# A change to a kernel

A Trainium2 kernel in Tile. Each change is traced through the code before it is run; then its result is given, and at the end why.

## The inputs

From the reference program:

~~~python
D_MODEL = 1024
BATCH = 1
SEQ = 256
DEPTH = 2
CTX_LEN = 256
GRID_W = 64
N_EVEN = (DEPTH + 1) // 2
N_ODD = DEPTH // 2
RMS_EPS = 1e-6
ADA_STD = 0.5 * D_MODEL ** -0.5
A_HEADS = 4
A_DK = 128
A_DV = 128
A_CHUNK = 64
A_WIDTH = A_HEADS * A_DV
B_GROUPS = 4
B_CH = 128
B_CHUNK = 128
B_WIDTH = B_GROUPS * B_CH
MIX_WIDTH = A_WIDTH + B_WIDTH
EVEN_IN = 3 * A_HEADS * A_DK + 2 * A_WIDTH + 2 * B_WIDTH
C_HEADS = 8
C_NOPE = 128
C_ROPE = 64
C_V = 128
C_QRANK = 384
C_KVRANK = 256
C_IN = C_QRANK + C_KVRANK + C_ROPE
Q_BLOCK = 128
ROPE_THETA = 10000.0
ATTN_SCALE = (C_NOPE + C_ROPE) ** -0.5
M_GROUPS = 4
M_PER_GROUP = 8
M_EXPERTS = M_GROUPS * M_PER_GROUP
M_TOPK = 2
M_FF = 512
M_ROWS = 256
kernel_name = 'hybrid_hgrn2_gmlp_mla_hmoe_dit'
_drawn_inputs = setup_inputs
def setup_inputs(seed: int = 0) -> dict:
    key = jax.random.key(seed)
    ks = iter(jax.random.split(key, 32))
    nrm = lambda shape, s: jax.random.normal(next(ks), shape, jnp.float32) * s
    gain = lambda shape: 1.0 + nrm(shape, 0.01)
    D = D_MODEL
    return {
        'x': nrm((BATCH, SEQ, D), 1.0),
        'c': nrm((BATCH, D), 1.0),
        'ctx': nrm((BATCH, CTX_LEN, D), 1.0),
        'c_ctx': nrm((D,), 1.0),
        'ada_w': nrm((DEPTH, D, 6 * D), ADA_STD),
        'ada_b': nrm((DEPTH, 6 * D), 0.01),
        'norm_mix_g': gain((DEPTH, D)),
        'norm_ffn_g': gain((DEPTH, D)),
        'ev_w_in': nrm((N_EVEN, D, EVEN_IN), D ** -0.5),
        'ev_lb_logits': nrm((N_EVEN + 1, A_HEADS * A_DK), 0.1),
        'ev_onorm_g': gain((N_EVEN, A_DV)),
        'ev_sgu_g': gain((N_EVEN, B_WIDTH)),
        'ev_w_s': nrm((N_EVEN, B_GROUPS, B_CHUNK, B_CHUNK), B_CHUNK ** -0.5),
        'ev_b_s': 1.0 + nrm((N_EVEN, B_GROUPS, B_CHUNK), 0.01),
        'ev_w_out': nrm((N_EVEN, MIX_WIDTH, D), MIX_WIDTH ** -0.5),
        'od_w_in': nrm((N_ODD, D, C_IN), D ** -0.5),
        'od_q_norm_g': gain((N_ODD, C_QRANK)),
        'od_w_uq': nrm((N_ODD, C_QRANK, C_HEADS * (C_NOPE + C_ROPE)), C_QRANK ** -0.5),
        'od_kv_norm_g': gain((N_ODD, C_KVRANK)),
        'od_w_ukv': nrm((N_ODD, C_KVRANK, C_HEADS * (C_NOPE + C_V)), C_KVRANK ** -0.5),
        'od_w_out': nrm((N_ODD, C_HEADS * C_V, D), (C_HEADS * C_V) ** -0.5),
        'moe_w_r1': nrm((DEPTH, D, M_GROUPS), D ** -0.5),
        'moe_b_r1': nrm((DEPTH, M_GROUPS), 0.01),
        'moe_w_r2': nrm((DEPTH, M_GROUPS, D, M_PER_GROUP), D ** -0.5),
        'moe_b_r2': nrm((DEPTH, M_GROUPS, M_PER_GROUP), 0.01),
        'moe_w_gu': nrm((DEPTH, M_EXPERTS, D, 2 * M_FF), D ** -0.5),
        'moe_w_dn': nrm((DEPTH, M_EXPERTS, M_FF, D), M_FF ** -0.5),
        'final_g': gain((D,)),
    }
def setup_inputs(seed=0):
    import zlib
    import numpy as np
    out = dict(_drawn_inputs(seed))
    spreads = {}
    factors = {'ctx': 2.858,
     'ada_b': 3.233,
     'norm_mix_g': 6.736,
     'norm_ffn_g': 5.628,
     'ev_lb_logits': 3.142,
     'ev_onorm_g': 8.0,
     'ev_sgu_g': 8.0,
     'ev_b_s': 8.0,
     'od_q_norm_g': 22.312,
     'od_kv_norm_g': 37.821,
     'moe_b_r1': 7.78,
     'moe_b_r2': 8.0,
     'final_g': 38.539}
    for name, (base, spread) in spreads.items():
        noise = np.random.default_rng([zlib.crc32(name.encode()), seed]).standard_normal(out[name].shape)
        drawn = base * np.exp(spread * noise) if base else spread * noise
        out[name] = __import__('jax').numpy.asarray(drawn.astype(out[name].dtype))
    for name, factor in factors.items():
        out[name] = (out[name] * factor).astype(out[name].dtype)
    return out
~~~

## The kernel

This version passes the check below. Parts that the changes do not touch are left out, as marked.

~~~python
from contextlib import ExitStack
import concourse.bass as bass
import concourse.tile as tile
from concourse import mybir
F32 = mybir.dt.float32
BF = mybir.dt.bfloat16
F32R = mybir.dt.float32r
I32 = mybir.dt.int32
AF = mybir.ActivationFunctionType
OP = mybir.AluOpType
AX = mybir.AxisListType
PSUM = bass.MemoryType.PSUM
DRAM = bass.MemoryType.DRAM
D = 1024
EPS = 1e-6
KC = 8
NE = 32
CAP = 64
GC = 2.0 * 0.7978845608028654 * 0.044715
def body(ctx, tc, I, out, dbg=None, stop=None):
    nc = tc.nc
    dbg = dbg or {}
    def open_wxa(l, n):
        wst = ExitStack()
        return wst, [wst.enter_context(tc.tile_pool(name=f"wxa{l}", bufs=n, side="right", reuse_waits="tile"))] * n
    consts = ctx.enter_context(tc.tile_pool(name="consts", bufs=1))
    wpa = ctx.enter_context(tc.tile_pool(name="wpa", bufs=2))
    wpb = ctx.enter_context(tc.tile_pool(name="wpb", bufs=2))
    dram = ctx.enter_context(tc.tile_pool(name="dram", bufs=1, space=DRAM))
    sm = ctx.enter_context(tc.tile_pool(name="sm", bufs=2))
    mm = nc.tensor.matmul
    tp = nc.tensor.transpose
    act = nc.scalar.activation
    V = nc.vector
    def dump(name, t):
        if name in dbg:
            nc.gpsimd.dma_start(dbg[name], t)
    nc.scalar.preload_act_table_set("natural_log_exp_and_others")
    crow = sm.tile([40, 128], F32, name="crow", bufs=1)
    for i, (src, n) in enumerate(((I["c"][0], 8), (I["c_ctx"], 8), (I["norm_mix_g"][0], 8), (I["ada_b"][0, 0:2 * D], 16))):
        nc.sync.dma_start(crow[8 * i:8 * i + n, :], src.rearrange("(k p) -> k p", p=128))
    xc = consts.tile([128, 4, D], F32, name="xc")
    for t in range(4):
        src = I["x"][0] if t < 2 else I["ctx"][0]
        nc.sync.dma_start(xc[:, t, :], src[(t % 2) * 128:(t % 2 + 1) * 128, :])
    jp = consts.tile([128, 128], F32, name="jp")
    nc.gpsimd.iota(jp, pattern=[[1, 128]], base=0, channel_multiplier=-1, allow_small_or_imprecise_dtypes=True)
    iota64 = consts.tile([128, CAP], F32, name="iota64")
    nc.gpsimd.iota(iota64, pattern=[[1, CAP]], base=0, channel_multiplier=0, allow_small_or_imprecise_dtypes=True)
    ident = consts.tile([128, 128], F32, name="ident")
    V.tensor_scalar(ident, jp, 0.0, None, op0=OP.is_equal)
    before = consts.tile([128, 128], BF, name="before")
    V.tensor_scalar(before, jp, 0.0, None, op0=OP.is_gt)
    ones = consts.tile([128, 128], BF, name="ones")
    V.memset(ones, 1.0)
    class Ps:
        def __init__(self, st, name, nacc, nbt, nad=0):
            self.pool = st.enter_context(tc.tile_pool(name=name, bufs=1, space=PSUM, reuse_waits="tile"))
            self.n = {"mm": nacc, "bt": nbt, "ad": nad}
        def __call__(self, tag, shape=(128, 512)):
            return self.pool.tile(list(shape), F32, name=tag, bufs=self.n[tag])
    def sigmoid_of(e, bound=True):
        if bound:
            V.tensor_scalar(e, e, 1.0e19, None, op0=OP.min)
        act(e, e, AF.Ln, bias=1.0)
        act(e, e, AF.Exp, scale=-1.0)
    def rsqrt(ss, n, inv):
        v = sm.tile([128, 8], F32, name="rs_v", bufs=4)[:, :n]
        y = sm.tile([128, 8], F32, name="rs_y", bufs=6)[:, :n]
        a = sm.tile([128, 8], F32, name="rs_a", bufs=4)[:, :n]
        V.tensor_scalar(v, ss, inv, EPS, op0=OP.mult, op1=OP.add)
        act(y, v, AF.Ln)
        act(y, y, AF.Exp, scale=-0.5)
        V.tensor_tensor(a, y, y, op=OP.mult)
        V.tensor_tensor(a, a, v, op=OP.mult)
        V.tensor_scalar(a, a, -0.5, 1.5, op0=OP.mult, op1=OP.add)
        V.tensor_tensor(y, y, a, op=OP.mult)
        return y
    def rstd_of(t, width, inv):
        ss = sm.tile([128, 1], F32, name="ss", bufs=4)
        junk = sm.tile([128, D], BF, name="junk", bufs=1)[:, :width]
        act(junk, t, AF.Square, accum_out=ss)
        return rsqrt(ss, 1, inv)
    def split(src, H, L):
        act(H, src, AF.Copy)
        V.tensor_tensor(L, src, H, op=OP.subtract)
    def mm3(out, lh, ll, rh, rl, start, stop):
        mm(out, lh, rh, start=start, stop=False, skip_group_check=True)
        mm(out, lh, rl, start=False, stop=False, skip_group_check=True)
        mm(out, ll, rh, start=False, stop=stop, skip_group_check=True)
    def bcast_row(pool, src, n, name, **kw):
        t = pool.tile([128, n], F32, name=name, **kw)
        nc.gpsimd.dma_start(t, bass.AP(tensor=src.tensor, offset=src.offset, ap=[[0, 128], [1, n]]))
        return t
    class Router:
        def __init__(self, l, NT, rs, cp, Q):
            self.l, self.NT, self.cp, self.Q = l, NT, cp, Q
            self.hs = [None] * NT
            wr = self.wr = cp.tile([128, KC, 36], F32, name="wr")
# ... lines 100 to 102 left out
            br = self.br = cp.tile([128, 36], F32, name="br")
# ... lines 104 to 108 left out
            self.io8 = cp.tile([128, 8], F32, name="io8")
            iota(self.io8, [[1, 8]], 0, 0)
            self.thr = cp.tile([128, 8], F32, name="thr")
            iota(self.thr, [[128, 8]], CAP, 0)
            self.cm = rs.tile([128, NT, 32], F32, name="cm")
            self.wsel = rs.tile([128, NT, 32], F32, name="wsel")
            self.nb = rs.tile([128, 32], F32, name="nb")
            self.nx = rs.tile([128, 1], I32, name="nx")
            self.lg = cp.tile([128, NT, 36], F32, name="lg")
        def tile(self, t, hs, A, S):
            cp, Q = self.cp, self.Q
            h2 = cp.tile([128, D], F32, name="h2", bufs=2)
            V.scalar_tensor_tensor(h2, xc[:, t, :], rstd_of(xc[:, t, :], D, 1.0 / D), A, op0=OP.mult, op1=OP.mult)
            V.tensor_tensor(h2, h2, S, op=OP.add)
            if t == 0:
                dump(f"h2_{self.l}", h2)
            h2T = cp.tile([128, KC, 128], F32, name="h2T", bufs=2)
            hv = h2.rearrange("t (p k) -> t k p", k=KC)
            for kk in range(2):
                p = Q("bt", (128, 4, 128))
                for k in range(4):
                    tp(p[:, k, :], hv[:, kk * 4 + k, :], ident)
                act(h2T[:, kk * 4:kk * 4 + 4, :], p, AF.Copy)
            pl = Q("bt")
            for k in range(KC):
                mm(pl[:, 0:36], h2T[:, k, :], self.wr[:, k, :], start=k == 0, stop=k == KC - 1)
            V.tensor_tensor(self.lg[:, t, :], pl[:, 0:36], self.br, op=OP.add)
            self.hs[t] = hs
            split(h2, hs[:, 0, :], hs[:, 1, :])
        def finish(self):
            NT, cp, Q, lg, l = self.NT, self.cp, self.Q, self.lg, self.l
            def small(shape, name, dt=F32):
                return cp.tile([128, NT] + shape, dt, name=name)
            def first_hot(x, m, n, name):
                q = small([n], name)
                V.tensor_tensor(q, x, m[:, :, None].to_broadcast([128, NT, n]), op=OP.is_equal)
                V.scalar_tensor_tensor(q, q, -16.0, self.io8[:, None, 0:n].to_broadcast([128, NT, n]),
                                       op0=OP.mult, op1=OP.add)
                mn = small([], name + "m")
                V.tensor_reduce(mn, q, axis=AX.X, op=OP.min)
                V.tensor_tensor(q, q, mn[:, :, None].to_broadcast([128, NT, n]), op=OP.is_equal)
                return q
            dump(f"lg{l}", lg)
# ... lines 152 to 156 left out
            V.tensor_tensor(pr, lg[:, :, 4:36].rearrange("p t (g e) -> p t g e", g=4),
                            gh[:, :, :, None].to_broadcast([128, NT, 4, 8]), op=OP.mult)
            l2 = small([8], "l2")
            V.tensor_reduce(l2, pr.rearrange("p t g e -> p t e g"), axis=AX.X, op=OP.add)
# ... lines 161 to 169 left out
            M = small([4, 8], "M")
            for t in range(NT):
                V.tensor_tensor(E2[:, t], gh[:, t, :, None].to_broadcast([128, 4, 8]),
                                h2h[:, t, None, :].to_broadcast([128, 4, 8]), op=OP.mult)
                V.tensor_tensor(M[:, t], gh[:, t, :, None].to_broadcast([128, 4, 8]),
                                h1[:, t, None, :].to_broadcast([128, 4, 8]), op=OP.mult)
            M = M.rearrange("p t g e -> p t (g e)")
            E2 = E2.rearrange("p t g e -> p t (g e)")
# ... lines 178 to 181 left out
            V.tensor_copy(Mb, M)
            prk = Q("bt", (128, 5, 32))
            for t in range(NT):
                mm(prk[:, t, :], before, Mb[:, t, :], start=t == 0, stop=t == 0, skip_group_check=True)
                for u in range(t):
                    mm(prk[:, t, :], ones, Mb[:, u, :], start=False, stop=u == t - 1, skip_group_check=True)
            for u in range(NT):
                mm(prk[:, 4, :], ones, Mb[:, u, :], start=False, stop=u == NT - 1, skip_group_check=True)
            cm = self.cm
            V.scalar_tensor_tensor(cm, prk[:, 0:NT, :], 1.0, M, op0=OP.add, op1=OP.mult)
            V.tensor_scalar(cm, cm, -1.0, None, op0=OP.add)
            dump(f"cm{l}", cm)
            nbm = cp.tile([128, 32, 8], F32, name="nbm")
            V.tensor_copy(nbm, prk[:, 4, :, None].to_broadcast([128, 32, 8]))
            V.tensor_tensor(nbm, nbm, self.thr[:, None, :].to_broadcast([128, 32, 8]), op=OP.is_gt)
            V.tensor_reduce(self.nb, nbm, axis=AX.X, op=OP.add)
            nxf = cp.tile([128, 1], F32, name="nxf")
            V.tensor_reduce(nxf, self.nb, axis=AX.X, op=OP.add)
            V.tensor_copy(self.nx, nxf)
            ge = small([4], "gex")
            V.tensor_tensor(ge, l1, gm[:, :, None].to_broadcast([128, NT, 4]), op=OP.subtract)
            act(ge, ge, AF.Exp)
            gs = small([], "gs")
# ... lines 205 to 214 left out
            V.tensor_tensor(m2, gs, m2, op=OP.mult)
            V.tensor_tensor(E1, E1, gs[:, :, None].to_broadcast([128, NT, 32]), op=OP.mult)
            V.tensor_tensor(E2, E2, m2[:, :, None].to_broadcast([128, NT, 32]), op=OP.mult)
            V.tensor_tensor(self.wsel, E1, E2, op=OP.add)
    def load(src, pool):
        r = []
        for i in range(2):
            w = pool.tile([128, 4, src.shape[1]], F32, name="w")
            nc.sync.dma_start(w, src[i * 512:(i + 1) * 512, :].rearrange("(k p) n -> p k n", p=128))
            r.append(w)
        return r
    mod = dram.tile([2, 6, 2, D], F32, name="mod")
    def even_layer(HL, main):
        pst = ExitStack()
        P = Ps(pst, "ps0", 4, 3, 1)
        W_in, W_out = I["ev_w_in"][0], I["ev_w_out"][0]
        with ExitStack() as st:
            ep = st.enter_context(tc.tile_pool(name="early", bufs=1))
            mp = st.enter_context(tc.tile_pool(name="mix0", bufs=1))
            cst = ep.tile([128, KC, 32], F32, name="cst")
            V.memset(cst, 0.0)
            pc = P("bt")
            tp(pc[:, 0:40], crow, ident[0:40, 0:40])
            ce = ep.tile([128, 40], F32, name="ce")
            act(ce[:, 0:16], pc[:, 0:16], AF.Exp, scale=-1.0)
# ... lines 240 to 242 left out
            V.tensor_copy(ce[:, 16:40], pc[:, 16:40])
            gmix, bcol = ce[:, 16:24], ce[:, 24:40]
            sbi = ep.tile([24, 24, 2], F32, name="sbi")
            nc.gpsimd.iota(sbi, pattern=[[1, 24], [0, 2]], base=0, channel_multiplier=-1,
                           allow_small_or_imprecise_dtypes=True)
            V.tensor_scalar(sbi, sbi, 0.0, None, op0=OP.is_equal)
            blk = ep.tile([128, 128], F32, name="blk")
# ... lines 250 to 253 left out
            for nm, op in (("inc0", OP.is_ge), ("inc1", OP.is_le), ("sfx0", OP.is_lt), ("sfx1", OP.is_gt)):
                tri[nm] = ep.tile([128, 128], F32, name=nm)
                V.scalar_tensor_tensor(tri[nm], jp, 0.0, blk, op0=op, op1=OP.mult)
            adab = ep.tile([24, 512], F32, name="adab")
            nc.gpsimd.dma_start(adab, I["ada_b"].rearrange("l (c n) -> (l c) n", n=512))
            gain = ep.tile([128, 3, 2, 128], F32, name="gain")
            V.memset(gain, 0.0)
            gains = {(1, 1): 0, (0, 4): 1, (1, 4): 2}
            for (l, g), i in gains.items():
                src = I["norm_mix_g" if g == 1 else "norm_ffn_g"][l]
                for j in range(4):
                    nc.gpsimd.dma_start(gain[32 * j:32 * j + 2, i], bass.AP(tensor=src.tensor, offset=src.offset + j * 128,
                                                                            ap=[[0, 2], [512, 2], [1, 128]]))
            def ada_load(l, c, pool):
                return load(I["ada_w"][l][:, c * 512:(c + 1) * 512], pool)
            def ada_chunk(l, c, w, cols=None):
                g, half = divmod(c, 2)
                pa = P("ad")
                for k in range(KC):
                    for j in range(4):
                        mm(pa[32 * j:32 * j + 32, 0:128], cst[:, k, :], w[k // 4][:, k % 4, j * 128:(j + 1) * 128],
                           start=k == 0, stop=cols is not None and k == KC - 1, skip_group_check=True)
                r = ep.tile([128, 128], F32, name="ada_r", bufs=2)
                if cols is not None:
                    act(r, pa[:, 0:128], AF.Copy)
                    tp(cols[:, c, :], r, ident)
                    return
                for j in range(4):
                    mm(pa[32 * j:32 * j + 2, 0:128], sbi[:, l * 12 + c, :], adab[:, j * 128:(j + 1) * 128],
                       start=False, stop=True, skip_group_check=True)
                if (l, g) in gains:
                    V.scalar_tensor_tensor(r, pa[:, 0:128], 1.0, gain[:, gains[l, g], half], op0=OP.add, op1=OP.mult)
                else:
                    act(r, pa[:, 0:128], AF.Copy)
                for j in range(4):
                    nc.gpsimd.dma_start(mod[l, g, :, half * 512 + j * 128:half * 512 + (j + 1) * 128],
                                        r[32 * j:32 * j + 2, :])
            hH = [HL.tile([128, KC, 256], F32R, name=f"hH{c}") for c in range(2)]
            hL = [HL.tile([128, KC, 256], F32R, name=f"hL{c}") for c in range(2)]
            rst = ExitStack()
            rp = rst.enter_context(tc.tile_pool(name="raw", bufs=5, side="right", reuse_waits="tile"))
            first = [ada_load(0, c, rp if c < 2 else (wpb, rp)[c == 3]) for c in range(4)]
            ahead = [load(W_in[:, 2048:2560], wpa)]
            raws = [mp.tile([128, 4, 512], F32, name=n) for n in ("sg", "catO")]
            raw = [raws[k // 4][:, k % 4, :] for k in range(KC)]
            dg = rp.tile([128, 4, 128], F32, name="diag", bufs=1)
            for t in range(4):
                V.tensor_scalar(dg[:, t, :], ident, rstd_of(xc[:, t, :], D, 1.0 / D), None, op0=OP.mult)
            for k in range(KC):
# ... lines 303 to 306 left out
                if k % 2:
                    act(raw[k], p, AF.Copy)
                else:
                    V.tensor_copy(raw[k], p)
            pcol = P("mm", (128, 4, 128))
            for c in range(4):
                ada_chunk(0, c, first[c], pcol)
            cols = ep.tile([128, 2, 2, 4, 2], F32, name="cols")
            pv_ = pcol.rearrange("p (g h) (b x) -> p g h b x", g=2, x=32)
            for g in range(2):
                for hf in range(2):
                    V.tensor_tensor(cols[:, g, hf], pv_[:, g, hf, :, 0:2],
                                    bcol[:, g * 8 + hf * 4:g * 8 + hf * 4 + 4, None].to_broadcast([128, 4, 2]), op=OP.add)
            cols = cols.rearrange("p g h b c -> p g (h b) c")
            V.scalar_tensor_tensor(cols[:, 1], cols[:, 1], 1.0, gmix[:, :, None].to_broadcast([128, KC, 2]),
                                   op0=OP.add, op1=OP.mult)
            def modulated(k):
                for c in range(2):
                    cs_ = slice(256 * c, 256 * c + 256)
                    V.tensor_scalar(raw[k][:, cs_], raw[k][:, cs_], cols[:, 1, k, c:c + 1], cols[:, 0, k, c:c + 1],
                                    op0=OP.mult, op1=OP.add)
                    split(raw[k][:, cs_], hH[c][:, k, :], hL[c][:, k, :])
            def tok(a, k, t):
                return a[t // 2][:, k, (t % 2) * 128:(t % 2 + 1) * 128]
            def load_head(h, pool):
                r = []
                for i in range(2):
                    w = pool.tile([128, 4, 4, 128], F32, name="w")
                    for part in range(4):
                        nc.sync.dma_start(w[:, :, part, :],
                                          W_in[i * 512:(i + 1) * 512, part * 512 + h * 128:part * 512 + (h + 1) * 128]
                                          .rearrange("(k p) n -> p k n", p=128))
                    r.append(w)
                return r
            todo = [(0, c) for c in range(4, 12)] + [(1, c) for c in range(12)]
            adaq = []
            def ada_ahead():
                if todo:
                    l, c = todo.pop(0)
                    adaq.append((l, c, ada_load(l, c, wpb)))
            def between(k, nxt):
                if k in (0, 2, 4) and adaq:
                    ada_chunk(*adaq.pop(0))
                    ada_ahead()
                if k == 4 and nxt is not None:
                    ahead.append(nxt())
            def proj(aH, aL, nxt, pre=None):
                w = ahead.pop(0)
                acc = [P("mm") for _ in range(4)]
                for k in range(KC):
                    if pre is not None:
                        pre(k)
                    WH = mp.tile([128, 512], F32R, name="WH", bufs=4)
                    WL = mp.tile([128, 512], F32R, name="WL", bufs=4)
                    split(w[k // 4][:, k % 4, :], WH, WL)
                    for t in range(4):
                        mm3(acc[t], tok(aH, k, t), tok(aL, k, t), WH, WL, k == 0, k == KC - 1)
                    between(k, nxt)
                return acc
            def evac(t, dst, p):
                act(dst, p, AF.Copy) if t % 2 else V.tensor_copy(dst, p)
            ada_ahead()
            acc = proj(hH, hL, lambda: load_head(0, wpa), modulated)
            rst.close()
            gst = ExitStack()
            gp = gst.enter_context(tc.tile_pool(name="gla", bufs=1, side="right", reuse_waits="tile"))
            l0 = bcast_row(gp, I["ev_lb_logits"][0], 512, "qT", bufs=2)
            l1 = bcast_row(gp, I["ev_lb_logits"][1], 512, "qT", bufs=2)
            lb = mp.tile([128, 512], F32, name="lb")
            olb = mp.tile([128, 512], F32, name="olb")
            ong = bcast_row(mp, I["ev_onorm_g"][0], 128, "ong")
            sgug = bcast_row(mp, I["ev_sgu_g"][0], 512, "sgug")
            bsr = mp.tile([4, 128], F32, name="bsr")
            nc.gpsimd.dma_start(bsr, I["ev_b_s"][0])
            wsr = gp.tile([128, 4, 128], F32, name="o2")
            nc.gpsimd.dma_start(wsr, I["ev_w_s"][0].rearrange("g t s -> t g s"))
            sg = mp.tile([128, 4, 512], F32, name="sg")
            for t in range(4):
                evac(t, sg[:, t, :], acc[t])
            for t in range(4):
                e = mp.tile([128, 512], F32, name="ge", bufs=2)
# ... lines 388 to 390 left out
                sv_ = sg[:, t, :].rearrange("p (h c) -> p h c", h=4)
                nc.gpsimd.tensor_tensor(sv_, sv_, ong[:, None, :].to_broadcast([128, 4, 128]), op=OP.mult)
            pws = P("bt")
            for g in range(4):
                tp(pws[:, g * 128:(g + 1) * 128], wsr[:, g, :], ident)
            wsT = mp.tile([128, 4, 128], F32, name="wsT")
            V.tensor_copy(wsT.rearrange("p g t -> p (g t)"), pws)
            pbs = P("bt")
            tp(pbs[:, 0:4], bsr, ident[0:4, 0:4])
            bsc = mp.tile([128, 4], F32, name="bsc")
            V.tensor_copy(bsc, pbs[:, 0:4])
            lm = gp.tile([128, 512], F32, name="o2")
# ... lines 403 to 412 left out
            for d in range(2):
                am[d] = gp.tile([128, 4, 128], F32, name=f"am{d}")
                nc.gpsimd.memset(am[d], 0.0)
            H = {}
            def head_proj(h, nxt):
                w = ahead.pop(0)
                acc = [P("mm") for _ in range(4)]
                for k in range(KC):
                    WH = mp.tile([128, 512], F32R, name="WH", bufs=4)
                    WL = mp.tile([128, 512], F32R, name="WL", bufs=4)
                    split(w[k // 4][:, k % 4].rearrange("p a n -> p (a n)"), WH, WL)
                    for t in range(4):
                        mm3(acc[t], tok(hH, k, t), tok(hL, k, t), WH, WL, k == 0, k == KC - 1)
                    between(k, nxt)
                q = gp.tile([128, 4, 128], F32, name="q")
                f = gp.tile([128, 4, 2, 128], F32, name="f", bufs=2)
                v = gp.tile([128, 4, 128], F32, name="v", bufs=2)
                for t in range(4):
                    act(f[:, t].rearrange("p a n -> p (a n)"), acc[t][:, 128:384], AF.Exp, scale=-1.0)
                    V.tensor_copy(q[:, t, :], acc[t][:, 0:128])
                    V.tensor_copy(v[:, t, :], acc[t][:, 384:512])
                pq = P("bt")
                for t in range(4):
                    tp(pq[:, t * 128:(t + 1) * 128], q[:, t, :], ident)
                qT = gp.tile([128, 512], F32, name="qT", bufs=2)
                act(qT, pq, AF.Copy)
                H[h] = (qT, f, v)
            catO = mp.tile([128, 4, 512], F32, name="catO")
            def gla(h):
# ... lines 442 to 445 left out
                sigmoid_of(ff)
                V.tensor_tensor(f8, f8, olb[:, None, hs].to_broadcast([128, 8, 128]), op=OP.mult)
                V.tensor_tensor(f8, f8, lb[:, None, hs].to_broadcast([128, 8, 128]), op=OP.add)
                lf = gp.tile([128, 4, 2, 128], F32, name="lf")
                act(lf.rearrange("p t d n -> p (t d n)"), ff, AF.Ln)
# ... lines 451 to 453 left out
                for d in range(2):
                    pb = P("bt")
                    for t in range(4):
                        mm(pb[:, t * 128:(t + 1) * 128], lf[:, t, d, :], tri[f"inc{d}"], start=True, stop=True)
                    eb = gp.tile([128, 512], F32, name=f"eb{d}")
                    act(eb, pb, AF.Exp)
                    kd[d] = gp.tile([128, 512], F32, name=f"kd{d}")
                    act(kd[d], pb, AF.Exp, scale=-1.0)
                    dec[d] = gp.tile([128, 8], F32, name=f"dec{d}")
                    off = 63 if d == 0 else 0
                    V.tensor_copy(dec[d], eb[:, off:512:64])
                    qd[d] = eb
                    V.tensor_tensor(eb, qT, eb, op=OP.mult)
                    pk = P("bt")
                    for t in range(4):
                        tp(pk[:, t * 128:(t + 1) * 128], kk[:, t, d, :], ident)
                    V.tensor_tensor(kd[d], kd[d], pk, op=OP.mult)
                    px = P("bt", (128, 4, 128))
                    mm(px, tri[f"sfx{d}"], lf[:, :, d, :], start=True, stop=True)
                    kt[d] = gp.tile([128, 4, 128], F32, name=f"kt{d}")
                    act(kt[d], px, AF.Exp)
                    nc.gpsimd.tensor_tensor(kt[d], kt[d], kk[:, :, d, :], op=OP.mult)
                for d in range(2):
                    psc = P("bt", (128, 4, 128))
                    for t in range(4):
                        mm(psc[:, t, :], kd[d][:, t * 128:(t + 1) * 128], qd[d][:, t * 128:(t + 1) * 128],
                           start=True, stop=True)
                    V.copy_predicated(am[d], tri[f"inc{d}"].bitcast(I32)[:, None, :].to_broadcast([128, 4, 128]), psc)
                order = {0: [(2, 0), (2, 1), (3, 0), (3, 1), (0, 0), (0, 1), (1, 0), (1, 1)],
                         1: [(3, 1), (3, 0), (2, 1), (2, 0), (1, 1), (1, 0), (0, 1), (0, 0)]}
                for d in range(2):
                    S[d] = gp.tile([128, 7, 128], F32, name=f"S{d}")
                    pd = [P("bt", (128, 4, 128)) for _ in range(2)]
                    for i in range(7):
                        t, hf = order[d][i]
                        sl = slice(64 * hf, 64 * hf + 64)
                        mm(pd[hf][:, i // 2, :], kt[d][sl, t, :], v[sl, t, :], start=True, stop=True)
                    for i in range(7):
                        t, hf = order[d][i]
                        if i == 0:
                            V.tensor_copy(S[d][:, 0, :], pd[hf][:, 0, :])
                        else:
                            V.scalar_tensor_tensor(S[d][:, i, :], S[d][:, i - 1, :], dec[d][:, t * 2 + hf:t * 2 + hf + 1],
                                                   pd[hf][:, i // 2, :], op0=OP.mult, op1=OP.add)
                po = P("bt", (128, 4, 128))
                for t in range(4):
                    mm(po[:, t, :], am[0][:, t, :], v[:, t, :], start=t == 0, stop=False, skip_group_check=True)
                    mm(po[:, t, :], am[1][:, t, :], v[:, t, :], start=False, stop=False, skip_group_check=True)
                for i in range(1, 8):
                    for d in range(2):
                        t, hf = order[d][i]
                        mm(po[64 * hf:64 * hf + 64, t, :], qd[d][:, t * 128 + 64 * hf:t * 128 + 64 * hf + 64],
                           S[d][:, i - 1, :], start=False, stop=i == 7, skip_group_check=True)
                o2 = gp.tile([128, 4, 128], F32, name="o2")
                act(o2, po, AF.Square)
                ss = sm.tile([128, 8], F32, name="ssh", bufs=2)
                V.tensor_reduce(ss[:, 0:4], o2, axis=AX.X, op=OP.add)
                rstd = rsqrt(ss[:, 0:4], 4, 1.0 / 128)
                V.tensor_tensor(o2, po, rstd[:, :, None].to_broadcast([128, 4, 128]), op=OP.mult)
                V.tensor_tensor(o2, o2, sg[:, :, hs], op=OP.mult)
                pt = P("bt")
                for t in range(4):
                    tp(pt[:, t * 128:(t + 1) * 128], o2[:, t, :], ident)
                act(catO[:, h, :], pt, AF.Copy)
            def gelu(dst, z):
                a = mp.tile([128, 512], F32, name="ge", bufs=2)
                act(a, z, AF.Square)
                V.scalar_tensor_tensor(a, a, 1.0 / 0.044715, z, op0=OP.add, op1=OP.mult)
                V.tensor_scalar(a, a, -43.0 / GC, None, op0=OP.max)
                act(a, a, AF.Exp, scale=-GC)
                sigmoid_of(a, bound=False)
                V.tensor_tensor(dst, a, z, op=OP.mult)
            cH, cL = [], []
            def cat_split(k):
                for c in range(2):
                    if k < 4:
                        split(catO[:, k, 256 * c:256 * c + 256], cH[c][:, k, :], cL[c][:, k, :])
                    else:
                        s_ = sv[:, 2 * c:2 * c + 2, (k - 4) * 128:(k - 3) * 128]
                        d_ = [a[c][:, k, :].rearrange("p (t n) -> p t n", t=2) for a in (cH, cL)]
                        split(s_, *d_)
            head_proj(0, lambda: load_head(1, wpa))
            for h in range(1, 4):
                gla(h - 1)
                head_proj(h, (lambda: load(W_in[:, 3072:3584], wpa)) if h == 3 else (lambda: load_head(h + 1, wpa)))
            gla(3)
            acc = proj(hH, hL, lambda: load(W_in[:, 2560:3072], wpa))
            sv = mp.tile([128, 4, 512], F32, name="sv")
            for t in range(4):
                evac(t, sv[:, t, :], acc[t])
            for t in range(4):
                gv = mp.tile([128, 512], F32, name="gv", bufs=2)
                gelu(gv, sv[:, t, :])
                bst = sm.tile([128, 6], F32, name="bst")
                V.bn_stats(bst, gv)
                mv = sm.tile([128, 2], F32, name="mv")
# ... lines 550 to 552 left out
                V.tensor_tensor(gv, gv, sgug, op=OP.mult)
                pv = P("bt", (128, 4, 128))
                for g in range(4):
                    mm(pv[:, g, :], wsT[:, g, :], gv[:, g * 128:(g + 1) * 128], start=True, stop=True)
                V.tensor_tensor(sv[:, t].rearrange("p (g c) -> p g c", g=4), pv,
                                bsc[:, :, None].to_broadcast([128, 4, 128]), op=OP.add)
            acc = proj(hH, hL, lambda: load(W_out[:, 0:512], wpa))
            zu = mp.tile([128, 4, 512], F32, name="sg")
            for t in range(4):
                evac(t, zu[:, t, :], acc[t])
            ahead.append(load(W_out[:, 512:1024], wpb))
            cH += [HL.tile([128, KC, 256], F32R, name=f"hH{c}") for c in range(2)]
            cL += [HL.tile([128, KC, 256], F32R, name=f"hL{c}") for c in range(2)]
            for t in range(4):
                gu = mp.tile([128, 512], F32, name="gv", bufs=2)
                gelu(gu, zu[:, t, :])
                V.tensor_tensor(gu, gu, sv[:, t, :], op=OP.mult)
                pt = P("bt", (128, 4, 128))
                for g in range(4):
                    tp(pt[:, g, :], gu[:, g * 128:(g + 1) * 128], ident)
                evac(t, sv[:, t].rearrange("p (g c) -> p g c", g=4), pt)
            w = ahead.pop(0)
            acc0 = [P("mm") for _ in range(4)]
            for k in range(KC):
                cat_split(k)
                WH = mp.tile([128, 512], F32R, name="WH", bufs=4)
                WL = mp.tile([128, 512], F32R, name="WL", bufs=4)
# ... lines 580 to 583 left out
        rs = main.enter_context(tc.tile_pool(name="rs0", bufs=1, reuse_waits="tile"))
        wst, wxa = open_wxa(0, 6)
        with ExitStack() as st:
            cp = st.enter_context(tc.tile_pool(name="out0", bufs=1, reuse_waits="tile"))
            R = Router(0, 4, rs, cp, P)
            def residual(t, half, p):
                hs = slice(half * 512, (half + 1) * 512)
                if t % 2 == 0:
                    g_ = mod[0, 2, t // 2]
                    gates[half] = cp.tile([128, 512], F32, name="gate", bufs=2)
                    nc.gpsimd.dma_start(gates[half], bass.AP(tensor=g_.tensor, offset=g_.offset + half * 512,
                                                             ap=[[0, 128], [1, 512]]))
                y = cp.tile([128, 512], F32, name="ymix", bufs=2)
                V.tensor_tensor(y, p, gates[half], op=OP.mult)
                (V if half else nc.gpsimd).tensor_tensor(xc[:, t, hs], xc[:, t, hs], y, op=OP.add)
            gates = {}
            for t in range(4):
                residual(t, 0, acc0[t])
            rows, w = {}, ahead[0]
            for c in range(2):
                rows[c] = (bcast_row(cp, mod[0, 4, c], D, "rA"), bcast_row(cp, mod[0, 3, c], D, "rS"))
                tiles = (2 * c, 2 * c + 1)
                acc = {t: P("mm") for t in tiles}
                for k in range(KC):
                    WH = cp.tile([128, 512], F32R, name="WH", bufs=3)
                    WL = cp.tile([128, 512], F32R, name="WL", bufs=3)
# ... lines 610 to 612 left out
                for t in tiles:
                    residual(t, 1, acc[t])
                    R.tile(t, HL.tile([128, 2, D], F32R, name=("hH0", "hL0", "hH1", "hL1")[t]), *rows[c])
# ... lines 616 to 618 left out
    def moe(R, wxa, nwb, ahead=None):
        l, NT, cm, wsel, nb, nx, hs = R.l, R.NT, R.cm, R.wsel, R.nb, R.nx, R.hs
        with ExitStack() as st:
            mo = st.enter_context(tc.tile_pool(name=f"moe{l}", bufs=1, reuse_waits="tile"))
            Q = Ps(st, f"psm{l}", 4, 2, 2)
            gate = [bcast_row(mo, mod[l, 5, c], D, f"gt{c}") for c in range(NT // 2)]
            bst_ = ExitStack()
            wxb = bst_.enter_context(tc.tile_pool(name=f"wxb{l}", bufs=nwb, reuse_waits="tile"))
            slots = [wpa] * 2 + [wpb] * 2 + wxa + [wxb] * nwb
            cnt = [0]
            def wtile():
                pool = slots[cnt[0] % len(slots)]
                cnt[0] += 1
                return pool.tile([128, 2, D], F32, name="w")
            def load(src, n):
                r = []
                for i in range(n):
                    w = wtile()
                    nc.sync.dma_start(w, src[i * 256:(i + 1) * 256, :].rearrange("(k p) n -> p k n", p=128))
                    r.append(w)
                return r
            def gather(places, weights, io):
                a = places.shape[2]
                P = mo.tile([128, NT, 128], F32R, name="P", bufs=2)
# ... lines 643 to 645 left out
                G = [Q("mm") for _ in range(2)]
# ... lines 647 to 651 left out
                Pw = mo.tile([128, NT, 128], F32, name="Pw")
                V.tensor_tensor(Pw.rearrange("p t (a n) -> p t a n", a=a), Pv.bitcast(F32),
                                weights[:, :, :, None].to_broadcast([128, NT, a, 128 // a]), op=OP.mult)
                Gs = mo.tile([128, 8, 128], F32, name="Gs")
                for c in range(2):
                    act(Gs[:, 4 * c:4 * c + 4].rearrange("p j n -> p (j n)"), G[c], AF.Copy)
                xT = mo.tile([128, 8, 128], F32, name="xT", bufs=2)
# ... lines 659 to 666 left out
                ws = mo.tile([128, 1], F32, name="ws", bufs=2)
                junk = mo.tile([128, 512], BF, name="wsj")[:, 0:NT * 128]
                act(junk, pt[:, 0:NT, :].rearrange("p t n -> p (t n)"), AF.Copy, accum_out=ws)
                PT = mo.tile([128, NT, 128], F32R, name="PT", bufs=2)
                V.tensor_scalar(PT, pt[:, 0:NT, :], 0.0, None, op0=OP.is_gt)
                return xT, PT, ws
            def gate_up(xT, par, wg):
# ... lines 674 to 679 left out
                h = mo.tile([128, 256], F32, name="hh", bufs=2)
# ... lines 681 to 687 left out
                hT = mo.tile([128, 2, 2, CAP], F32, name="hT", bufs=4)
                act(hT.rearrange("p c j s -> p j c s"), ph[:, 0:256].rearrange("p (j c s) -> p j c s", j=2, c=2), AF.Copy)
                return hT
            def down(hT, wd, PT, ws):
# ... lines 692 to 697 left out
                y = [mo.tile([128, 2, 512], F32R, name=f"y{c}") for c in range(2)]
# ... lines 699 to 701 left out
                for t in range(NT):
                    for c in range(2):
# ... lines 704 to 707 left out
                        g = mo.tile([128, 512], F32, name="g", bufs=2)
                        V.tensor_tensor(g, cb, gate[t // 2][:, hs_], op=OP.mult)
                        V.tensor_tensor(xc[:, t, hs_], xc[:, t, hs_], g, op=OP.add)
            def overflow(ov, n):
                NB_ = 16
                inc = ov.tile([128, 32], F32, name="inc", bufs=2)
                V.tensor_copy(inc, nb)
                for sh in (1, 2, 4, 8, 16):
                    nxt = ov.tile([128, 32], F32, name="inc", bufs=2)
# ... lines 717 to 719 left out
                sta = ov.tile([128, 32], F32, name="sta")
                V.tensor_tensor(sta, inc, nb, op=OP.subtract)
                ib = ov.tile([128, NB_, 32], F32, name="ib")
                nc.gpsimd.iota(ib, pattern=[[1, NB_], [0, 32]], base=0, channel_multiplier=0,
                               allow_small_or_imprecise_dtypes=True)
                ie = ov.tile([128, NB_, 32], F32, name="ie")
                nc.gpsimd.iota(ie, pattern=[[0, NB_], [1, 32]], base=0, channel_multiplier=0,
                               allow_small_or_imprecise_dtypes=True)
                io = ov.tile([128, 128], F32, name="io")
                nc.gpsimd.iota(io, pattern=[[1, 128]], base=0, channel_multiplier=0,
                               allow_small_or_imprecise_dtypes=True)
                oh = ov.tile([128, NB_, 32], F32, name="oh")
                oh2 = ov.tile([128, NB_, 32], F32, name="oh2")
# ... lines 733 to 736 left out
                ebf = ov.tile([128, NB_], F32, name="ebf")
                V.tensor_reduce(ebf, ie, axis=AX.X, op=OP.add)
                ebi = ov.tile([128, NB_], I32, name="ebi")
# ... lines 740 to 743 left out
                r0 = ov.tile([128, NB_], F32, name="r0")
                V.tensor_reduce(r0, ib, axis=AX.X, op=OP.add)
                with tc.For_i(0, n, 1) as i:
                    eb = nc.values_load(ebi[0:1, bass.ds(i, 1)], engines=[mybir.EngineType.SP], min_val=0, max_val=NE - 1)
                    wg, wd = [], []
                    for j in range(6):
                        w = (wxa[0] if j < len(wxa) else wpb).tile([128, 2, D], F32, name="w")
# ... lines 751 to 754 left out
                    row = ov.tile([128, 33], F32, name="row")
                    V.tensor_copy(row[:, 0:32], oh[:, bass.ds(i, 1), :].rearrange("p a e -> p (a e)"))
                    V.tensor_copy(row[:, 32:33], r0[:, bass.ds(i, 1)])
                    tmp = ov.tile([128, NT, 32], F32, name="tmp")
                    cme = ov.tile([128, NT, 1], F32, name="cme")
                    we = ov.tile([128, NT, 1], F32, name="we")
# ... lines 761 to 766 left out
            def pair(p):
                return gather(cm[:, :, 2 * p:2 * p + 2], wsel[:, :, 2 * p:2 * p + 2], iota64)
# ... lines 769 to 782 left out
            with ExitStack() as ost:
                ov = ost.enter_context(tc.tile_pool(name=f"ov{l}", bufs=1, reuse_waits="tile"))
# ... lines 785 to 787 left out
    def odd_layer(HL, main):
        rs = main.enter_context(tc.tile_pool(name="rs1", bufs=1, reuse_waits="tile"))
        wst, wxa = open_wxa(1, 4)
        with ExitStack() as st:
            lp = st.enter_context(tc.tile_pool(name="mla", bufs=1, reuse_waits="tile"))
            Q = Ps(st, "psa", 4, 4)
            W_in = I["od_w_in"][0]
            cs = lp.tile([128, 2, 2, 32], F32, name="cs")
            nc.gpsimd.dma_start(cs, I["rope"].rearrange("(t p) a n -> p t a n", p=128))
            gr = lp.tile([5, 128], F32, name="gr")
# ... lines 798 to 801 left out
            gcol = lp.tile([128, 5], F32, name="gcol")
            V.tensor_copy(gcol, pg[:, 0:5])
            gate = bcast_row(lp, mod[1, 2, 0], D, "gate")
            rows = lp.tile([32, 128], F32, name="mrow")
# ... lines 806 to 808 left out
            cols = lp.tile([128, 2, 2, KC], F32, name="mcol")
            V.tensor_copy(cols.rearrange("p g c k -> p (g c k)"), pm[:, 0:32])
            hT = lp.tile([128, KC, 512], F32, name="hT")
            dg = lp.tile([128, 4, 128], F32, name="diag")
# ... lines 813 to 821 left out
            def normT(p, width, t, dst, g0):
                n = width // 128
                q = lp.tile([128, 384], F32, name="nrm", bufs=2)[:, 0:width]
                act(q, p, AF.Copy)
                rstd = rstd_of(p, width, 1.0 / width)
                dn = lp.tile([128, 128], F32, name="dn", bufs=2)
# ... lines 828 to 834 left out
            def rope(dst, src, t, nh):
                sv = src.rearrange("p h (a b n) -> p h a b n", a=2, b=2)
                dv = dst.rearrange("p h (a b n) -> p h a b n", a=2, b=2)
                for a in range(2):
                    c = cs[:, t, 0, None, a * 16:a * 16 + 16].to_broadcast([128, nh, 16])
                    s = cs[:, t, 1, None, a * 16:a * 16 + 16].to_broadcast([128, nh, 16])
                    tmp = lp.tile([128, 8, 16], F32, name="rtmp", bufs=2)[:, 0:nh]
# ... lines 842 to 844 left out
                    tmp = lp.tile([128, 8, 16], F32, name="rtmp", bufs=2)[:, 0:nh]
# ... lines 846 to 848 left out
            qnT = lp.tile([128, 3, 256], F32, name="qnT")
            kvT = lp.tile([128, 2, 512], F32, name="kvT")
            krT = lp.tile([128, 512], F32, name="krT")
# ... lines 852 to 858 left out
            for t in range(4):
# ... lines 860 to 862 left out
                kr = lp.tile([128, 2, 64], F32, name="kr", bufs=2)
# ... lines 864 to 873 left out
            ap = att.enter_context(tc.tile_pool(name="att", bufs=1, reuse_waits="tile"))
            qT = ap.tile([128, 8, 256], F32, name="qT")
            qr = ap.tile([128, 2, 8, 64], F32, name="qr")
            qrT = ap.tile([128, 4, 256], F32, name="qrT")
            for c in range(2):
                wq = []
                for i in range(2):
                    w = wpa.tile([128, 3, 2, 192], F32, name="w")
# ... lines 882 to 904 left out
            for hh in range(2):
                w = wpb.tile([128, 2, 4, 256], F32, name="w")
# ... lines 907 to 909 left out
            knT = ap.tile([128, 8, 512], F32, name="knT")
            vv = ap.tile([128, 4, D], F32, name="vv")
# ... lines 912 to 925 left out
            for h in range(8):
                hb = slice(64 * (h % 2), 64 * (h % 2) + 64)
                PT = ap.tile([128, 4, 256], F32, name="PT", bufs=2)
                for t in range(2):
# ... lines 930 to 933 left out
                    mx = sm.tile([128, 2], F32, name="amx", bufs=4)
                    V.tensor_reduce(mx[:, 0:1], p, axis=AX.X, op=OP.max)
                    V.tensor_scalar(mx[:, 1:2], mx[:, 0:1], -sc, None, op0=OP.mult)
                    P = ap.tile([128, 4, 128], F32, name="P", bufs=2)
                    sa = sm.tile([128, 1], F32, name="asum", bufs=4)
# ... lines 939 to 950 left out
            cp = st.enter_context(tc.tile_pool(name="out1", bufs=1, reuse_waits="tile"))
            R = Router(1, 2, rs, cp, Q)
            rA, rS = bcast_row(cp, mod[1, 4, 0], D, "rA"), bcast_row(cp, mod[1, 3, 0], D, "rS")
            for half in range(2):
                w = load(I["od_w_out"][0][:, half * 512:(half + 1) * 512], wpa)
                hs = slice(half * 512, (half + 1) * 512)
                for t in range(2):
# ... lines 958 to 960 left out
                    y = cp.tile([128, 512], F32, name="ymix", bufs=2)
                    V.tensor_tensor(y, p, gate[:, hs], op=OP.mult)
                    V.tensor_tensor(xc[:, t, hs], xc[:, t, hs], y, op=OP.add)
                    if half:
                        R.tile(t, HL.tile([128, 2, D], F32R, name=f"h2p{t}"), rA, rS)
            R.finish()
        return wst, wxa, R
    with ExitStack() as main:
        HL = main.enter_context(tc.tile_pool(name="hl", bufs=1))
# ... lines 970 to 977 left out
    with ExitStack() as main:
        HL = main.enter_context(tc.tile_pool(name="hl1", bufs=1, reuse_waits="tile"))
# ... lines 980 to 983 left out
    with tc.tile_pool(name="fin", bufs=2) as fp:
        fg = bcast_row(fp, I["final_g"], D, "fg")
        for t in range(2):
            o = fp.tile([128, D], F32, name="fo")
            V.scalar_tensor_tensor(o, xc[:, t, :], rstd_of(xc[:, t, :], D, 1.0 / D), fg, op0=OP.mult, op1=OP.mult)
            nc.sync.dma_start(out[0, t * 128:(t + 1) * 128, :], o)
_INS = ['x', 'c', 'ctx', 'c_ctx', 'ada_w', 'ada_b', 'norm_mix_g', 'norm_ffn_g', 'ev_w_in', 'ev_lb_logits',
# ... lines 991 to 993 left out
def rope_table():
    import numpy as np
    half, grid_w, seq = 32, 64, 256
    inv = np.float32(10000.0) ** (-np.arange(0, half, 2, dtype=np.float32) / np.float32(half))
    r = np.repeat(np.arange(seq // grid_w, dtype=np.float32), grid_w)
    col = np.tile(np.arange(grid_w, dtype=np.float32), seq // grid_w)
    ang = np.concatenate([r[:, None] * inv, col[:, None] * inv], axis=1).astype(np.float32)
    return np.stack([np.cos(ang), np.sin(ang)], axis=1).astype(np.float32)
def kernel(**inputs):
# ... lines 1003 to 1006 left out
    arrays, I = {}, {}
    for name in _INS + ["rope"]:
        a = rope_table() if name == "rope" else np.ascontiguousarray(inputs[name])
        arrays[f"in_{name}_dram"] = a
        I[name] = nc.dram_tensor(f"in_{name}_dram", a.shape, mybir.dt.from_np(a.dtype), kind="ExternalInput").ap()
    out = nc.dram_tensor("out_0_dram", (1, 256, 1024), F32, kind="ExternalOutput").ap()
# ... lines 1013 to 1018 left out
~~~

## The check

Each version is built for the chip and then run in the instruction-level simulator with its race detector on. The run must end, and the outputs must be finite and agree with the reference within bounds. A version can fail by a data race, a semaphore race, a deadlock, NaN or inf, wrong values, a read of memory that it has not written, or a refusal by the build. The simulator fills memory that was never written with NaN and refuses most reads of bytes that still belong to an earlier tile. Tile gives a tile its slot at its first write; tiles of one tag take their slots in the order in which the code first writes them, while other ready work may be reordered; a deadlock over slots is found when the kernel is built.

## Change 1, to the kernel above

~~~diff
--- before.py
+++ after.py
@@ -38,7 +38,7 @@
     nc.scalar.preload_act_table_set("natural_log_exp_and_others")
     crow = sm.tile([40, 128], F32, name="crow", bufs=1)
     for i, (src, n) in enumerate(((I["c"][0], 8), (I["c_ctx"], 8), (I["norm_mix_g"][0], 8), (I["ada_b"][0, 0:2 * D], 16))):
-        nc.sync.dma_start(crow[8 * i:8 * i + n, :], src.rearrange("(k p) -> k p", p=128))
+        nc.scalar.dma_start(crow[8 * i:8 * i + n, :], src.rearrange("(k p) -> k p", p=128))
     xc = consts.tile([128, 4, D], F32, name="xc")
     for t in range(4):
         src = I["x"][0] if t < 2 else I["ctx"][0]
@@ -218,7 +218,7 @@
             V.tensor_tensor(self.wsel, E1, E2, op=OP.add)
     def load(src, pool):
         r = []
-        for i in range(2):
+        for i in range(src.shape[0] // 512):
             w = pool.tile([128, 4, src.shape[1]], F32, name="w")
             nc.sync.dma_start(w, src[i * 512:(i + 1) * 512, :].rearrange("(k p) n -> p k n", p=128))
             r.append(w)
@@ -292,8 +292,12 @@
             hL = [HL.tile([128, KC, 256], F32R, name=f"hL{c}") for c in range(2)]
             rst = ExitStack()
             rp = rst.enter_context(tc.tile_pool(name="raw", bufs=5, side="right", reuse_waits="tile"))
-            first = [ada_load(0, c, rp if c < 2 else (wpb, rp)[c == 3]) for c in range(4)]
-            ahead = [load(W_in[:, 2048:2560], wpa)]
+            first, w0 = {}, []
+            for hf in range(2):
+                for g in range(2):
+                    first[2 * g + hf] = ada_load(0, 2 * g + hf, wpb if (hf, g) == (1, 0) else rp)
+                w0 += load(W_in[hf * 512:(hf + 1) * 512, 2048:2560], wpa)
+            ahead = [w0]
             raws = [mp.tile([128, 4, 512], F32, name=n) for n in ("sg", "catO")]
             raw = [raws[k // 4][:, k % 4, :] for k in range(KC)]
             dg = rp.tile([128, 4, 128], F32, name="diag", bufs=1)
@@ -308,22 +312,22 @@
                     act(raw[k], p, AF.Copy)
                 else:
                     V.tensor_copy(raw[k], p)
-            pcol = P("mm", (128, 4, 128))
-            for c in range(4):
-                ada_chunk(0, c, first[c], pcol)
-            cols = ep.tile([128, 2, 2, 4, 2], F32, name="cols")
-            pv_ = pcol.rearrange("p (g h) (b x) -> p g h b x", g=2, x=32)
-            for g in range(2):
-                for hf in range(2):
-                    V.tensor_tensor(cols[:, g, hf], pv_[:, g, hf, :, 0:2],
+            pcol = P("bt", (128, 4, 128))
+            cols = [ep.tile([128, 2, 4, 2], F32, name=f"cols{hf}") for hf in range(2)]
+            def first_cols(hf):
+                for g in range(2):
+                    ada_chunk(0, 2 * g + hf, first[2 * g + hf], pcol)
+                    V.tensor_tensor(cols[hf][:, g], pcol[:, 2 * g + hf].rearrange("p (b x) -> p b x", x=32)[:, :, 0:2],
                                     bcol[:, g * 8 + hf * 4:g * 8 + hf * 4 + 4, None].to_broadcast([128, 4, 2]), op=OP.add)
-            cols = cols.rearrange("p g h b c -> p g (h b) c")
-            V.scalar_tensor_tensor(cols[:, 1], cols[:, 1], 1.0, gmix[:, :, None].to_broadcast([128, KC, 2]),
-                                   op0=OP.add, op1=OP.mult)
+                V.scalar_tensor_tensor(cols[hf][:, 1], cols[hf][:, 1], 1.0,
+                                       gmix[:, 4 * hf:4 * hf + 4, None].to_broadcast([128, 4, 2]), op0=OP.add, op1=OP.mult)
             def modulated(k):
+                if k % 4 == 0:
+                    first_cols(k // 4)
+                co = cols[k // 4][:, :, k % 4]
                 for c in range(2):
                     cs_ = slice(256 * c, 256 * c + 256)
-                    V.tensor_scalar(raw[k][:, cs_], raw[k][:, cs_], cols[:, 1, k, c:c + 1], cols[:, 0, k, c:c + 1],
+                    V.tensor_scalar(raw[k][:, cs_], raw[k][:, cs_], co[:, 1, c:c + 1], co[:, 0, c:c + 1],
                                     op0=OP.mult, op1=OP.add)
                     split(raw[k][:, cs_], hH[c][:, k, :], hL[c][:, k, :])
             def tok(a, k, t):
@@ -344,8 +348,8 @@
                 if todo:
                     l, c = todo.pop(0)
                     adaq.append((l, c, ada_load(l, c, wpb)))
-            def between(k, nxt):
-                if k in (0, 2, 4) and adaq:
+            def between(k, nxt, first=False):
+                if k in ((4, 5, 6) if first else (0, 2, 4)) and adaq:
                     ada_chunk(*adaq.pop(0))
                     ada_ahead()
                 if k == 4 and nxt is not None:
@@ -361,7 +365,7 @@
                     split(w[k // 4][:, k % 4, :], WH, WL)
                     for t in range(4):
                         mm3(acc[t], tok(aH, k, t), tok(aL, k, t), WH, WL, k == 0, k == KC - 1)
-                    between(k, nxt)
+                    between(k, nxt, pre is not None)
                 return acc
             def evac(t, dst, p):
                 act(dst, p, AF.Copy) if t % 2 else V.tensor_copy(dst, p)
~~~

### Trace

1. The diff, hunk by hunk.
 - The `crow` loads move from `nc.sync` to `nc.scalar`; four DMAs into `crow`, tag "crow" of `sm`.
 - `load` takes its trip count from `src.shape[0] // 512` instead of 2; tag "w" of `wpa`, `wpb`, `rp`.
 - `first` becomes a dict filled in the order 0, 2, 1, 3; chunk 1 now goes to `wpb` and chunk 2 to `rp`; `w0` is loaded in two halves, one after chunk 2 and one after chunk 3.
 - `pcol` moves from tag "mm" to "bt"; `cols` becomes two [128,2,4,2] tiles; `first_cols(hf)` runs inside `modulated(k)` at k = 0 and 4.
 - `between` gets a `first` flag that moves its pops from k = 0, 2, 4 to 4, 5, 6; `proj` passes `pre is not None`.

2. `crow`. `nc.scalar.dma_start(crow[8 * i:8 * i + n, :], ...)` writes rows 0-7, 8-15, 16-23 and 24-39, so all 40 rows that `tp(pc[:, 0:40], crow, ident[0:40, 0:40])` reads. A plain, uncast copy from the ACT queue is HWDGE and legal by the DMA page of the Trainium skill. Could the transpose start early? Its dependency is on the tile `crow`, and Tile generates the semaphores whichever queue issues the DMA. Closed.

3. `load`. Callers with the two-argument (src, pool) form include: `I["ada_w"][l][:, ...]` has 1024 rows, giving 2 tiles; `W_in[:, 2560:3072]` and `W_in[:, 3072:3584]` 1024, 2; `W_out` has MIX_WIDTH = 512 + 512 = 1024, 2; `od_w_out` has 8 * 128 = 1024, 2. The new `W_in[hf * 512:(hf + 1) * 512, 2048:2560]` has 512 rows, 1 tile. `w0 +=` thus ends with [rows 0-511, rows 512-1023], and `w[k // 4][:, k % 4, :]` reads row block k. `moe` defines its own `load(src, n)`, untouched.

4. `first` keys. hf=0: `2*g+hf` = 0, 2; hf=1: 1, 3. Pool choice: `(hf, g) == (1, 0)` is chunk 1 in `wpb`. Tag "w" of `rp` sees c0 (2 tiles), c2 (2), c3 (2): six tiles in 5 slots. The sixth needs c0's first tile released by `ada_chunk(0, 0, ...)`. Does that chunk wait on anything behind the sixth load? It reads `cst`, both c0 tiles and `P("ad")`; all are written before it without the sixth tile. The second half of `w0` follows the sixth load in code, and is read only from k = 4. No cycle.

5. `wpb`. Chunk 1 fills both slots. `ada_ahead()` just before `proj` then loads (0,4) into `wpb`, written in code before chunk 1's readers, which sit at `modulated(4)`. Is this a wait for ever? Chunk (0,1) depends on `first[1]`, a free "ad" bank, and the V work of step 7; none depends on the (0,4) load. The first reader of (0,4) is `ada_chunk(*adaq.pop(0))`, which under `(4, 5, 6) if first` is at k = 4, after `proj` called `pre(4)`. With the old (0, 2, 4), chunk (0,4) would have been written before chunk (0,1); on the one "ad" bank that would have been a cycle. The new tuple avoids it.

6. Loads inside the first `proj`. k = 4: chunk (0,4), load (0,5), then `nxt()` = `load_head(0, wpa)`; k = 5: chunk (0,5), load (0,6); k = 6: chunk (0,6), load (0,7). The second tile of `load_head` needs `w0[1]` released, whose last reader is the split at k = 7. The (0,6) load stands after it in code on the same sync queue, and chunk (0,6) stands before split 7. Were SP, PE, ACT and DVE all held to code order, load (0,6) would wait behind the head load, the head load on split 7, and split 7 behind the `act(r, pa...)` of chunk (0,6).
 Does Tile hold that order? The order fixed by slots is per tag: `wpa` "w" and `wpb` "w" are separate pools. The (0,6) load's own needs are `wpb` slots released by chunk (0,4); it is ready while the head load is not, and ready work may be reordered. Split 7 needs WH/WL slots (4 bufs) freed by the matmuls of k = 3, also free of chunk (0,6). The dependency graph with slots is acyclic: chunk (0,4) → load (0,6) → chunk (0,6); mm k = 3 → split 7 → head tile 2. A scheduler that places only ready instructions gets through; a small doubt about strict placement remains.

7. `first_cols`. Chunk c writes `pa[32*j:32*j+32, 0:128]` for j = 0..3, all 128 partitions; `start=k == 0` per quadrant clears only that quadrant of the "ad" bank by the skill's PSUM page, and stop comes at k = 7. `r` is a full copy, then `tp(cols[:, c, :], r, ident)` fills `pcol[:, c]`. In `first_cols` the argument is `pcol`, so the local `cols` of `ada_chunk` is not the new list. The V read takes `pcol[:, 2*g+hf]` as [128,4,32][:, :, 0:2] = [128,4,2], written just before; `bcol[:, g*8+hf*4 : +4, None]` broadcasts to the same shape. One PSUM input, legal for VectorE.
 Is the unwritten part of `pcol` read at hf = 0? Only columns 0 and 2 are read then, 1 and 3 at hf = 1. The transposes at k = 4 clear bits of the bank but not data, and columns 0 and 2 are no longer needed. PE writes against V reads of this bank are serialized by Tile's bank tracking.

8. Values. The old index after the rearrange was k = h*4 + b; the new `co = cols[k // 4][:, :, k % 4]` is [128, g, c]. k = 0 gives hf 0, b 0; k = 5 gives hf 1, b 1; k = 7 gives hf 1, b 3. `gmix[:, 4*hf:4*hf+4, None]` matches k. `co[:, 1, c:c+1]` is scale and `co[:, 0, ...]` shift, as before, each a [128,1] fp32. `cols[hf]` is written at k = 0 and k = 4 and first read later in the same call of `modulated`.

9. PSUM slots. `Ps(pst, "ps0", 4, 3, 1)` is 8 banks in all, unchanged. `pcol` is [128,4,128] fp32, 2 KiB, one bank, and holds one of 3 "bt" slots from k = 0 to k = 4. `acc` needs all four "mm" banks in `proj`, which is likely why `pcol` moved off "mm". Nothing printed in `proj` takes "bt"; `pws` and `pbs` come after and can use the others, and `pcol` gets its slot before them by write order. Lines 303 to 306, where `p` is made, are left out; those tiles are first written earlier and freed by the copies into `raw[k]`, whichever tag they use. No `start=True` of a chunk touches an "mm" bank, so the open groups of `acc` keep their bits.

10. `raw` pool closing. `first[3]` is now read inside `proj`; `rst.close()` follows `proj` in code, and `gla` is opened with `reuse_waits="tile"`, so its first writes over these bytes wait for the chunk 3 matmuls. The dict `first` and the parameter `first` of `between` do not meet: `between` never indexes the dict. Pops in the first `proj` remain three, so the later (l, c) sequence and the `mod` writes are unchanged in number. `head_proj` calls `between(k, nxt)` with the default and keeps 0, 2, 4. SBUF growth is only the split of a 128-byte `cols` tile in two.

11. Weighing. No fault of values, shapes or unwritten bytes was found. The riskiest new access is the early (0,4) load into `wpb` ahead of chunk 1's readers, closed by `k in ((4, 5, 6) if first else (0, 2, 4))` after `first_cols(1)`. The remaining doubt is a slot deadlock in step 6, should a blocked head load hold up ready loads on the sync queue. The forecast is a pass.

Verdict before the run: it passes the check (chance of passing: 87 in 100).

### Result

The version passed the check.

## Why change 1 passed

A near version deadlocked:

~~~text
DeadlockException: Deadlock detected!
Tile w_282 (needed by I-283, InstDMACopy from kernel.py::223) is waiting for a slot of tag 'w' (without tag= or offset=, a tile's tag is its name) of pool 'wpb' (bufs=2); all of that tag's slots are held by w_162, w_164.
Tile w_1069 (needed by I-1070, InstDMACopy from kernel.py::340) is waiting for a slot of tag 'w' (without tag= or offset=, a tile's tag is its name) of pool 'wpa' (bufs=2); all of that tag's slots are held by w_691, w_696.
[cut]
~~~

From that version to this one:

~~~diff
--- before.py
+++ after.py
@@ -349,6 +349,6 @@
                     l, c = todo.pop(0)
                     adaq.append((l, c, ada_load(l, c, wpb)))
-            def between(k, nxt):
-                if k in (0, 2, 4) and adaq:
+            def between(k, nxt, first=False):
+                if k in ((4, 5, 6) if first else (0, 2, 4)) and adaq:
                     ada_chunk(*adaq.pop(0))
                     ada_ahead()
@@ -366,5 +366,5 @@
                     for t in range(4):
                         mm3(acc[t], tok(aH, k, t), tok(aL, k, t), WH, WL, k == 0, k == KC - 1)
-                    between(k, nxt)
+                    between(k, nxt, pre is not None)
                 return acc
             def evac(t, dst, p):
~~~

The easiest place to break is the two-slot tag "w" of `wpb`. Chunk 1 now sits there: `wpb if (hf, g) == (1, 0) else rp`. Its last reader is `first_cols(1)`, which `modulated` calls at k = 4. Before `proj`, `ada_ahead()` already queues chunk (0,4) into the same two slots, so that load cannot land until chunk 1 has been read.

With `if k in (0, 2, 4) and adaq`, the pop comes at k = 0. `ada_chunk` for (0,4) then takes the single "ad" bank (`Ps(pst, "ps0", 4, 3, 1)`) in code order ahead of chunk 1. It needs the blocked load; the load needs chunk 1 read; chunk 1 needs the "ad" bank behind it. That closes the cycle.

The near version's message fits: `w_282`, needed by a copy in `load`, waits for `wpb`, "held by w_162, w_164", likely chunk 1's two tiles. The wait of `w_1069` on `wpa` is likely downstream: line 340 is the copy in `load_head`, and the holders `w_691` and `w_696`, five numbers apart like a tile with four copies, are likely head 0's tiles rather than `w0`, so a later head load waits for a `head_proj` that is stuck behind the first `proj`.

`(4, 5, 6) if first`, fed by `pre is not None`, puts the first pop after `pre(4)`, so chunk 1 is read first. The rule, that tiles of one tag are first written in code order, is the checker's; the counts come from the code.

On a chip. No chip run of this version is shown, and a pass in the simulator leaves that open.

The trace in hindsight. The forecast was right. Step 5 decided it: it named the cycle over the one "ad" bank under `(0, 2, 4)` and the tuple that avoids it, which the near version's message bears out.

Step 6 left open whether a blocked head load holds up the later `wpb` loads; the pass settles that for this build. It is false where it says that the (0,6) load needs `wpb` slots released by chunk (0,4): each load fills both slots, so (0,5) takes those and (0,6) needs the ones that chunk (0,5) releases. The graph stays acyclic, because none of these steps waits for the head load.

Step 9 is false in "Nothing printed in `proj` takes "bt"": `first_cols` runs inside `proj` through `pre(k)`. The tile is made before, by `pcol = P("bt", (128, 4, 128))`, but its first write, hence its slot, comes in `proj`. One of three "bt" slots still serves, so the conclusion stands.

Step 9 also leaned on the left-out lines that make `p`, without harm.

To carry over. When the reader of a prefetched tile is moved later, list the loads queued behind it in the same slots and check that no consumer of those loads takes a slot of a tag that the reader needs too, here "ad", in code order before that reader.
